# A change to a kernel

A Trainium2 kernel in Tile for eight cores. Each change is traced through the code before it is run; then its result is given, and at the end why.

## The inputs

From the reference program:

~~~python
D_MODEL = 2048
BATCH = 1
SEQ = 1024
DEPTH = 1
D_MIX = D_MODEL
POOL_WIDTH = D_MIX // 2
N_POOL_GROUPS = 4
POOL_GROUP_WIDTH = POOL_WIDTH // N_POOL_GROUPS
POOL_WINDOWS = (2, 4, 8, 16)
ATTN_WIDTH = D_MIX - POOL_WIDTH
HEAD_DIM = 128
N_HEADS = ATTN_WIDTH // HEAD_DIM
N_KV_HEADS = 2
HEAD_GROUP = N_HEADS // N_KV_HEADS
IDX_HEADS = 16
IDX_DIM = 64
TOPK_MAX = 256
ATTN_BLOCK = 128
N_BUCKETS = 32
MAX_DISTANCE = 128
N_GROUPS = 4
EXPERTS_PER_GROUP = 8
N_EXPERTS = N_GROUPS * EXPERTS_PER_GROUP
TOPK_EXPERTS = 2
D_EXPERT = D_MODEL // 4
MOE_BLOCK = 128
EPS = 1e-6
NEG_INF = -1e30
P_IN = (POOL_WIDTH + N_HEADS * HEAD_DIM + 2 * N_KV_HEADS * HEAD_DIM
        + IDX_HEADS * IDX_DIM + IDX_DIM + IDX_HEADS)
kernel_name = "hybrid_pool_dsa_hmoe_block"
_drawn_inputs = setup_float32
def setup_float32(seed: int = 0) -> dict:
    key = jax.random.key(0)
    ks = jax.random.split(key, 20)
    f32 = jnp.float32
    nrm = lambda k, shape, sc: jax.random.normal(k, shape, f32) * sc
    return {
        "x": nrm(ks[0], (BATCH, SEQ, D_MODEL), 1.0),
        "c": nrm(ks[1], (BATCH, D_MODEL), 1.0),
        "w_ada": nrm(ks[2], (DEPTH, D_MODEL, 6 * D_MODEL), 0.5 * D_MODEL ** -0.5),
        "b_ada": nrm(ks[3], (DEPTH, 6 * D_MODEL), 0.02),
        "g_mix": 1.0 + nrm(ks[4], (DEPTH, D_MODEL), 0.05),
        "w_in": nrm(ks[5], (DEPTH, D_MODEL, P_IN), D_MODEL ** -0.5),
        "w_pool": nrm(ks[6], (DEPTH, N_POOL_GROUPS, POOL_GROUP_WIDTH, POOL_GROUP_WIDTH), POOL_GROUP_WIDTH ** -0.5),
        "pool_scale": 1.0 + nrm(ks[7], (DEPTH, POOL_WIDTH), 0.1),
        "rel_bias": nrm(ks[8], (N_BUCKETS, N_HEADS), 0.5),
        "w_out": nrm(ks[9], (DEPTH, D_MIX, D_MODEL), D_MIX ** -0.5),
        "g_ffn": 1.0 + nrm(ks[10], (DEPTH, D_MODEL), 0.05),
        "w_group": nrm(ks[11], (DEPTH, D_MODEL, N_GROUPS), D_MODEL ** -0.5),
        "b_group": nrm(ks[12], (DEPTH, N_GROUPS), 0.01),
        "w_router": nrm(ks[13], (DEPTH, D_MODEL, N_EXPERTS), D_MODEL ** -0.5),
        "b_router": nrm(ks[14], (DEPTH, N_EXPERTS), 0.01),
        "w_gate": nrm(ks[15], (DEPTH, N_EXPERTS, D_MODEL, D_EXPERT), D_MODEL ** -0.5),
        "w_up": nrm(ks[16], (DEPTH, N_EXPERTS, D_MODEL, D_EXPERT), D_MODEL ** -0.5),
        "w_down": nrm(ks[17], (DEPTH, N_EXPERTS, D_EXPERT, D_MODEL), D_EXPERT ** -0.5),
        "g_final": 1.0 + nrm(ks[18], (D_MODEL,), 0.05),
    }
def setup_float32(seed=0):
    import zlib
    import numpy as np
    out = dict(_drawn_inputs(seed))
    spreads = {}
    factors = {'g_mix': 3.957, 'rel_bias': 4.409, 'g_ffn': 3.101, 'b_group': 8.0, 'b_router': 8.0}
    for name, (base, spread) in spreads.items():
        noise = np.random.default_rng([zlib.crc32(name.encode()), seed]).standard_normal(out[name].shape)
        drawn = base * np.exp(spread * noise) if base else spread * noise
        out[name] = __import__('jax').numpy.asarray(drawn.astype(out[name].dtype))
    for name, factor in factors.items():
        out[name] = (out[name] * factor).astype(out[name].dtype)
    return out
def setup_inputs():
    return {k: jnp.asarray(v).astype(jnp.bfloat16) for k, v in setup_float32(0).items()}
~~~

## The kernel

This version passes the check below. Parts that the changes do not touch are left out, as marked.

~~~python
import math
from contextlib import ExitStack
import numpy as np
import ml_dtypes
import concourse.bass as bass
from concourse import mybir
from concourse.libnrt import (
    PhysicalAddress,
    get_dma_mask_from_physical,
    logical_to_physical_core_id,
)
from concourse.kernels.custom_comms.mesh import (
    tile_mesh_allgather_device,
    tile_mesh_alltoall_device,
)
BF = mybir.dt.bfloat16
F32 = mybir.dt.float32
F16 = mybir.dt.float16
U32 = mybir.dt.uint32
I32 = mybir.dt.int32
ALU = mybir.AluOpType
ACT = mybir.ActivationFunctionType
X = mybir.AxisListType.X
bf16 = ml_dtypes.bfloat16
RG = [list(range(8))]
CORES = ("core_a", "core_b", "hbm")
EPS = 1e-6
NEG = -1e30
TOPK = 256
N_BISECT = 14
MP = [(0, 256), (256, 512), (768, 512), (1280, 512), (1792, 256)]
MP_AT = [(0, 0), (0, 2048), (1, 0), (1, 4096), (0, 6144)]
CAP = 128
DBG = None
def input_shard_spec():
    return {
        "x": (None, CORES, None),
        "c": (None, CORES),
        "w_ada": (None, CORES, None),
        "w_gate": (None, CORES, None, None),
        "w_up": (None, CORES, None, None),
        "w_down": (None, CORES, None, None),
    }
def _bucket_onehot():
    d = np.maximum(255 - np.arange(384), 0)
    rf = np.maximum(d, 1).astype(np.float32)
    large = 16 + (np.log(rf / np.float32(16)) / np.float32(math.log(8.0)) * np.float32(16)).astype(np.int32)
    large = np.minimum(large, 31)
    b = np.where(d < 16, d, large)
    return (np.arange(32)[:, None] == b[None, :]).astype(bf16)
def _pool_tables():
    tab = np.zeros((8, 128, 4, 2, 128), np.float32)
    t = np.arange(128)
    for pid in range(8):
        for g, w in enumerate((2, 4, 8, 16)):
# ... lines 56 to 58 left out
            W = (win * inv[None, :] - np.eye(128, dtype=np.float32))[::-1]
            tab[pid, :, g, 0] = W
            if pid > 0:
                rel = -1 - np.arange(16)
                P = (rel[:, None] > t[None, :] - w) * inv[None, :]
                tab[pid, 16 * (pid - 1):16 * pid, g, 1] = P
    return tab.reshape(8, 128, 4 * 2 * 128).astype(np.float16)
def kernel(tc, ins, outs):
    with tc.manual_schedule(engines={mybir.EngineType.PE, mybir.EngineType.SP}):
        emit(tc, ins, outs)
def emit(tc, ins, outs):
    nc = tc.nc
    V, S, PE, G, SP = nc.vector, nc.scalar, nc.tensor, nc.gpsimd, nc.sync
# ... lines 72 to 86 left out
    def dbg(name, ap):
        if DBG is None:
            return
        t = nc.dram_tensor("dbg_" + name, list(ap.shape), ap.dtype)
        G.dma_start(out=t[:], in_=ap)
    def after(inst, *deps):
        for d in deps:
            tc.add_manual_dep(inst.ins, d.ins.name, mybir.DependencyInfo(
                mybir.DependencyClass.Sync, mybir.DependencyReason.DATA), reason="issue order")
        return inst
    with tc.sbuf_pool(name="w", bufs=5) as wp, tc.sbuf_pool(name="p", bufs=1) as pool, ExitStack() as late, \
            tc.psum_pool(name="ps", bufs=2) as psb, tc.psum_pool(name="ps2", bufs=4) as pss, \
            tc.tile_pool(name="dr", bufs=1, space=bass.MemoryType.DRAM) as dr:
        def T(shape, dt, name, bufs=1, tag=None):
            return pool.tile(shape, dt, name=name, tag=tag or name, bufs=bufs)
# ... lines 102 to 105 left out
        def A1(shape, dt, name, bufs=1, tag=None):
            return pool1.tile(shape, dt, name=name, tag=tag or name, bufs=bufs)
        def A(shape, dt, name, bufs=1, tag=None):
            return cur[0].tile(shape, dt, name=name, tag=tag or name, bufs=bufs)
        def f4k(shape, dt, name):
            return A1(shape, dt, name, bufs=4, tag="f4k")
        def W(name, second=False):
            return wpools[1 if second else 0].tile([128, 8192], BF, name=name, tag="w")
        def PB(name, shape=(128, 1024), dt=F32):
            return psb.tile(list(shape), dt, name=name, tag="big")
        def PS(name, shape=(128, 512), dt=F32):
            return pss.tile(list(shape), dt, name=name, tag="sm")
        stream = []
        def bulk(out, in_, *deps):
            d = SP.dma_start(out=out, in_=in_)
            if len(stream) >= 2:
                after(d, stream[-2])
            after(d, *deps)
            stream.append(d)
            return d
        def bulk2(*args, **kw):
            for _ in bulk2_steps(*args, **kw):
                pass
        def bulk2_steps(out, in_, n, *deps, first=(), each=None):
            ends = (0, 4, 10, 16) if each else (0, 6, 11, 16) if n == 16 else range(n + 1)
            for i in range(len(ends) - 1):
                s = slice(ends[i], ends[i + 1])
                bulk(out[:, s], in_[:, s], *(next(each) if each else first if i == 0 else deps))
                if each:
                    yield
        cT = T([128, 2], BF, "cT")
        S.dma_start(out=cT[:], in_=ins["c"][0].rearrange("(k p) -> p k", p=128), allow_slow_non_contiguous=True)
# ... lines 138 to 140 left out
        S.dma_start(out=pidc[:], in_=d_pid[bass.ds(pid, 1)].rearrange("o p f -> (o p) f"))
        identf, antif = pidc[:, 32:160], pidc[:, 160:288]
        bias_rows = T([128, 128], BF, "bias_rows")
        G.dma_start(out=bias_rows[0:96, :], in_=ins["b_ada"][0].rearrange("(r f) -> r f", f=128))
        G.dma_start(out=bias_rows[96:112, :], in_=ins["g_mix"][0].rearrange("(r f) -> r f", f=128))
        G.dma_start(out=bias_rows[112:128, :], in_=ins["g_ffn"][0].rearrange("(r f) -> r f", f=128))
        cb = T([128, 512], BF, "cb")
        S.dma_start(out=cb[:], in_=d_cbf[:])
        ident, J, triu_t, ones_t = (cb[:, i * 128:(i + 1) * 128] for i in range(4))
        wa = {}
        def load_ada(s, *deps):
            t = W(f"wada{s}")
            wv = t[:].rearrange("p (h k n) -> p h k n", h=2, k=2)
            src = ins["w_ada"][0].rearrange("(k p) n -> p k n", p=128)
            for h in range(4):
                c0 = s * 4096 + h * 1024
                bulk(wv[:, h // 2, :, (h % 2) * 1024:(h % 2 + 1) * 1024], src[:, :, c0:c0 + 1024], *(deps if h == 2 else ()))
            wa[s] = wv
        load_ada(0, xb_dma)
        def win_chunk(name, c0, n, *deps):
            t = W(name)
            v = t[:, 0:16 * n].rearrange("p (k n) -> p k n", k=16)
            bulk2(v, ins["w_in"][0].rearrange("(k p) n -> p k n", p=128)[:, :, c0:c0 + n], 16, *deps)
            return v
        cf = T([128, 2], F32, "cf")
        V.tensor_copy(out=cf[:], in_=cT[:])
        ce = T([128, 2], F32, "ce")
        V.tensor_scalar(out=ce[:], in0=cf[:], scalar1=-1.0, scalar2=80.0, op0=ALU.mult, op1=ALU.min)
        S.activation(out=ce[:], in_=ce[:], func=ACT.Exp)
        V.tensor_scalar(out=ce[:], in0=ce[:], scalar1=1.0, scalar2=None, op0=ALU.add)
        V.reciprocal(out=ce[:], in_=ce[:])
        sil = T([128, 2], F32, "sil")
        V.tensor_tensor(out=sil[:], in0=cf[:], in1=ce[:], op=ALU.mult)
        silb = T([128, 2, 2], BF, "silb")
        V.tensor_copy(out=silb[:, :, 0], in_=sil[:])
        V.tensor_tensor(out=silb[:, :, 1], in0=sil[:], in1=silb[:, :, 0], op=ALU.subtract)
        modT = T([128, 96], F32, "modT")
        def mod_section(slot0, nslots, mid=None):
            n = nslots * 32
            src = T([128, n], F32, f"mod_src{slot0}")
            for s in range(slot0, slot0 + nslots):
                ps = PB(f"ps_mod{s}", (128, 64))
                for ct in range(32):
                    for k in range(2):
                        PE.matmul(ps[:, 2 * ct:2 * ct + 2],
                                  lhsT=wa[s][:, ct // 16, k, (ct % 16) * 128:(ct % 16 + 1) * 128],
                                  rhs=silb[:, k, :], start=(k == 0), stop=(k == 1))
                last = V.tensor_reduce(out=src[:, (s - slot0) * 32:(s - slot0 + 1) * 32],
                                       in_=ps[:].rearrange("p (c two) -> p c two", two=2), axis=X, op=ALU.add)
                yield
            allp = A1([128, 8, n], F32, f"mod_all{slot0}", tag="mod_all")
            c0 = slot0 * 32
            tile_mesh_allgather_device(tc, allp[:], src[:], "R p f -> S p R f", replica_groups=RG, stream="mod")
            if mid is not None:
                mid()
            yield last
            V.tensor_reduce(out=modT[:, c0:c0 + n], in_=allp[:].rearrange("p r c -> p c r"), axis=X, op=ALU.add)
            V.tensor_tensor(out=modT[:, c0:c0 + n], in0=modT[:, c0:c0 + n], in1=bT[:, c0:c0 + n], op=ALU.add)
        def bias_columns():
            psT = PS("ps_bias", (128, 128), BF)
            PE.transpose(psT[:], bias_rows[:], ident)
            V.tensor_copy(out=bT[:], in_=psT[:])
        bT = T([128, 128], F32, "bT")
        mhalf = T([128, 1], F32, "mhalf")
        G.memset(mhalf[:], -0.5)
        def rsqrt(ss, name):
            v = T([128, 1], F32, f"v_{name}")
            y = T([128, 1], F32, f"r_{name}")
            G.tensor_scalar(out=v[:], in0=ss, scalar1=1.0 / 2048, scalar2=EPS, op0=ALU.mult, op1=ALU.add)
            G.tensor_tensor(out=y[:], in0=v[:], in1=mhalf[:], op=ALU.pow)
            return y
        def warm(n):
            ps = PB("ps_warm", (128, 512))
            for i in range(n):
                PE.matmul(ps[:], lhsT=cb[:, 0:128], rhs=cb[:], start=(i == 0), stop=(i == n - 1))
        m0 = mod_section(0, 1, bias_columns)
        next(m0)
        mod0 = next(m0)
        xn_t = W("xn")
        xn = xn_t[:].bitcast(F32)[:, 0:2048]
        ss1 = T([128, 1], F32, "ss1")
        S.activation(out=xn, in_=xb[:], func=ACT.Square, accum_out=ss1[:])
        r1 = rsqrt(ss1[:], "1")
        for i in range(2):
            V.tensor_scalar(out=xn[:, i * 1024:(i + 1) * 1024], in0=xb[:, i * 1024:(i + 1) * 1024], scalar1=r1[:],
                            scalar2=None, op0=ALU.mult)
        hhi = A1([128, 16, 128], BF, "hhi")
        hlo = A1([128, 16, 128], BF, "hlo")
        xts = []
        for q in range(0, 16, 4):
# ... lines 231 to 234 left out
        warm(9)
        next(m0, None)
        sh1 = modT[:, 0:16]
        a1 = T([128, 16], F32, "a1")
        V.scalar_tensor_tensor(out=a1[:], in0=modT[:, 16:32], scalar=1.0, in1=bT[:, 96:112], op0=ALU.add, op1=ALU.mult)
# ... lines 240 to 254 left out
        def proj_steps(ps, wv, n, act_t, cut=16, cs=slice(None)):
            order = [(t, k) for ks in (range(cut), range(cut, 16)) for t in act_t for k in ks]
            for i, (t, k) in enumerate(order):
                PE.matmul(ps[:, 0:n], lhsT=t[:, k, :], rhs=wv[:, k, cs], start=(i == 0), stop=(i == len(order) - 1))
                yield
        def proj(wv, n, psname, act_t=(hhi, hlo)):
            ps = PS(psname)
            for _ in proj_steps(ps, wv, n, act_t):
                pass
            return ps
        d_win = ins["w_in"][0].rearrange("(k p) n -> p k n", p=128)
        wB_t = A1([128, 16, 80], BF, "winB", tag="oh")
        wC0_t = W("winC0")
        wC = [wC0_t[:].rearrange("p (k n) -> p k n", k=16)]
        for i in range(4):
            bulk(wC[0][:, 4 * i:4 * i + 4], d_win[:, 4 * i:4 * i + 4, 2560:3072], *((mod0,) if i == 1 else ()))
        bulk(wB_t[:], d_win[:, :, 3584:3664])
        wC.append(win_chunk("winC1", 3072, 512))
# ... lines 273 to 286 left out
        def zero_table(*deps):
            n = MP[len(d_T)][1]
            t = dr.tile([1152, n], BF, name=f"d_T{len(d_T)}")
            bulk(t[0:1024, :].rearrange("(a p) f -> p a f", p=128), zer[:, 0:n].unsqueeze(1).to_broadcast([128, 8, n]), *deps)
            d_T.append(t)
        for q in range(3):
# ... lines 293 to 295 left out
        for _ in range(16):
            next(c0_steps)
        psB = proj(wB_t[:], 80, "psB")
        kif = A1([128, 144], F32, "kif")
        kif_i = S.copy(out=kif[:, 0:64], in_=psB[:, 0:64])
        S.copy(out=kif[:, 64:144], in_=psB[:, 0:80])
        wi = kif[:, 128:144]
        for _ in range(8):
            next(c0_steps)
        psKi = PS("psKi", (128, 128))
        PE.transpose(psKi[:], kif[:, 0:128], antif)
        payi = A1([128, 256], BF, "payi")
        S.copy(out=payi[:, 0:128], in_=psKi[:])
        V.tensor_tensor(out=payi[:, 128:256], in0=psKi[:], in1=payi[:, 0:128], op=ALU.subtract)
        kvi = A1([128, 8, 256], BF, "kvi", tag="kvi")
        tile_mesh_allgather_device(tc, kvi[:], payi[:], "R p f -> S p R f", replica_groups=RG, stream="kvi")
        for _ in c0_steps:
            pass
        oh = A1([32, 384], BF, "ohb")
        after(G.dma_start(out=oh[:], in_=d_oh[:]), kif_i)
        farb = T([128, 8], BF, "farb")
        after(G.dma_start(out=farb[:], in_=ins["rel_bias"][31:32, :].to_broadcast([128, 8])), kif_i)
        relb = T([32, 8], BF, "relb")
        after(G.dma_start(out=relb[:], in_=ins["rel_bias"][:]), kif_i)
        poolw = A1([128, 4, 2, 128], F16, "poolw")
        after(G.dma_start(out=poolw[:].rearrange("p a b c -> p (a b c)"),
                          in_=d_pool[bass.ds(pid, 1)].rearrange("o p f -> (o p) f")), kif_i)
        wpool = A1([128, 4, 2, 256], BF, "wpool")
        after(G.dma_start(out=wpool[:], in_=ins["w_pool"][0].rearrange("g (k p) d -> p g k d", p=128)), kif_i)
        psc_r = T([8, 128], BF, "psc_r")
        after(G.dma_start(out=psc_r[:], in_=ins["pool_scale"][0].rearrange("(r f) -> r f", f=128)), kif_i)
        wr = T([128, 16, 36], BF, "wr")
        after(G.dma_start(out=wr[:, :, 0:4], in_=ins["w_group"][0].rearrange("(k p) n -> p k n", p=128),
                          allow_slow_non_contiguous=True), kif_i)
        after(G.dma_start(out=wr[:, :, 4:36], in_=ins["w_router"][0].rearrange("(k p) n -> p k n", p=128),
                          allow_slow_non_contiguous=True), kif_i)
        rbb = T([128, 36], BF, "rbb")
        after(G.dma_start(out=rbb[:, 0:4], in_=ins["b_group"][0:1, :].to_broadcast([128, 4])), kif_i)
        after(G.dma_start(out=rbb[:, 4:36], in_=ins["b_router"][0:1, :].to_broadcast([128, 32])), kif_i)
        qin = f4k([128, 16, 2, 64], BF, "qin")
        qiT = A1([128, 16, 128], BF, "qiT")
        def qi_evac(ps, half):
            pv = ps[:].rearrange("p (h d) -> p h d", h=8)
            S.copy(out=qin[:, half * 8:half * 8 + 8, 0, :], in_=pv)
            V.tensor_tensor(out=qin[:, half * 8:half * 8 + 8, 1, :], in0=pv,
                            in1=qin[:, half * 8:half * 8 + 8, 0, :], op=ALU.subtract)
        def qi_transposes(half):
            q = half * 8
            ps = PS(f"psqi{q}", (128, 1024), BF)
            for j in range(8):
                PE.transpose(ps[:, j * 128:(j + 1) * 128], qin[:, q + j].rearrange("p a b -> p (a b)"), ident)
            S.copy(out=qiT[:, q:q + 8, :].rearrange("p a b -> p (a b)"), in_=ps[:])
        qi_evac(psC0, 0)
        awi = T([128, 16], F32, "awi")
        swi = T([128, 16], F32, "swi")
        S.activation(out=awi[:], in_=wi, func=ACT.Abs)
        S.activation(out=swi[:], in_=wi, func=ACT.Sign)
        kvt = A([128, 8, 1024], BF, "kvt")
        u16 = A1([128, 1024], F16, "u16")
        halo = A1([128, 1024], F16, "halo", tag="kvi")
        h16 = A1([128, 16, 128], F16, "h16")
        G.tensor_tensor(out=h16[:], in0=hhi[:], in1=hlo[:], op=ALU.add)
        qhi = A([128, 8, 128], BF, "qhi")
        qlo = A([128, 8, 128], BF, "qlo")
        modT_late = {}
        def lo_of(dst, ps, hv, name):
            t = A1([128, 512], F32, name, tag="uf", bufs=2)
            S.copy(out=t[:], in_=ps)
            G.tensor_tensor(out=dst, in0=t[:], in1=hv, op=ALU.subtract)
        def kv_exchange(pay, vhl, kf):
            psV = PS("psV")
            PE.matmul(psV[:], lhsT=J, rhs=vhl[:], start=True, stop=True)
            S.copy(out=pay[:, 512:1024], in_=psV[:])
            psK = PS("psK", (128, 256))
            for j in range(2):
                PE.transpose(psK[:, j * 128:(j + 1) * 128], kf[:, j * 128:(j + 1) * 128], antif)
            kT = f4k([128, 256], F32, "kT")
            payv = pay[:, 0:512].rearrange("p (a two b) -> p a two b", a=2, two=2)
            S.copy(out=payv[:, :, 0, :], in_=psK[:].rearrange("p (a b) -> p a b", a=2))
            S.copy(out=kT[:], in_=psK[:])
            G.tensor_tensor(out=payv[:, :, 1, :], in0=kT[:].rearrange("p (a b) -> p a b", a=2), in1=payv[:, :, 0, :],
                            op=ALU.subtract)
            tile_mesh_allgather_device(tc, kvt[:], pay[:], "R p f -> S p R f", replica_groups=RG, stream="kvt")
        def work():
            psA = PS("psA")
            yield from proj_steps(psA, wA, 512, (hhi, hlo))
            pay = A1([128, 1024], BF, "pay")
            kf = f4k([128, 512], F32, "kf")
            S.copy(out=kf[:], in_=psA[:])
            vhl = f4k([128, 512], BF, "vhl")
            S.copy(out=vhl[:, 0:256], in_=psA[:, 256:512])
            G.tensor_tensor(out=vhl[:, 256:512], in0=kf[:, 256:512], in1=vhl[:, 0:256], op=ALU.subtract)
            gbias = f4k([8, 384], BF, "gbias")
            pg = PS("ps_gb")
            PE.matmul(pg[0:8, 0:384], lhsT=relb[:], rhs=oh[:], start=True, stop=True)
            S.copy(out=gbias[:], in_=pg[0:8, 0:384])
            G.dma_start(out=d_g[:], in_=gbias[:])
            G.tensor_copy(out=far[:], in_=farb[:])
            base = d_g[0:1, 0:1]
            G.dma_start(out=near[:], in_=bass.AP(base.tensor, base.offset, [[1, 128], [384, 8], [1, 256]]))
            yield
            for half in range(2):
                ps = PS(f"psG{half}")
                for m, _ in enumerate(proj_steps(ps, wG[half], 512, (h16,))):
                    if half == 0 and m == 12:
                        kv_exchange(pay, vhl, kf)
                    yield
                S.copy(out=u16[:, half * 512:(half + 1) * 512], in_=ps[:])
            tile_mesh_allgather_device(tc, halo[:], u16[0:16], "R p f -> S (R p) f", replica_groups=RG, stream="halo")
            qf = f4k([128, 1024], F32, "qf")
            for half in range(2):
                ps = PS(f"psE{half}")
                yield from proj_steps(ps, wE[half], 512, (hhi, hlo))
                S.mul(out=qf[:, half * 512:(half + 1) * 512], in_=ps[:], mul=float(128 ** -0.5))
            for _ in range(3):
                next(m1)
                yield
            for q in range(0, 8, 4):
                ps = PS(f"psqT{q}")
                for j in range(4):
                    PE.transpose(ps[:, j * 128:(j + 1) * 128], qf[:, (q + j) * 128:(q + j + 1) * 128], identf)
                hv = qhi[:, q:q + 4, :].rearrange("p a b -> p (a b)")
                S.copy(out=hv, in_=ps[:])
                lo_of(qlo[:, q:q + 4, :].rearrange("p a b -> p (a b)"), ps[:], hv, f"qf{q}")
                yield
        d_g = dr.tile([8, 384], BF, name="d_g")
        far = T([128, 8], F32, "far")
        near = A([128, 8, 256], BF, "near")
        a2 = T([128, 16], F32, "a2")
        sh2 = modT[:, 48:64]
        g1b = T([128, 2, 16], BF, "g1b")
        def row_over_partitions(ps, hl, k0, n):
            for j in range(n):
                for i in range(2):
                    PE.matmul(ps[:, j * 128:(j + 1) * 128], lhsT=hl[:, i, k0 + j:k0 + j + 1].to_broadcast([128, 128]),
                              rhs=ident, start=(i == 0), stop=(i == 1))
        g2b = T([128, 2, 16], BF, "g2b")
        wrs = T([128, 2, 16, 36], BF, "wrs")
        lgc = T([128, 36], F32, "lgc")
        def late_mod():
            V.scalar_tensor_tensor(out=a2[:], in0=modT[:, 64:80], scalar=1.0, in1=bT[:, 112:128], op0=ALU.add, op1=ALU.mult)
            V.tensor_copy(out=g1b[:, 0], in_=modT[:, 32:48])
            V.tensor_tensor(out=g1b[:, 1], in0=modT[:, 32:48], in1=g1b[:, 0], op=ALU.subtract)
            wrf = f4k([128, 16, 36], F32, "wrf")
            V.tensor_tensor(out=wrf[:], in0=wr[:], in1=a2[:].unsqueeze(2).to_broadcast([128, 16, 36]), op=ALU.mult)
            S.copy(out=wrs[:, 0], in_=wrf[:])
            V.tensor_tensor(out=wrs[:, 1], in0=wrf[:], in1=wrs[:, 0], op=ALU.subtract)
            V.tensor_copy(out=g2b[:, 0], in_=modT[:, 80:96])
            V.tensor_tensor(out=g2b[:, 1], in0=modT[:, 80:96], in1=g2b[:, 0], op=ALU.subtract)
            shb = T([128, 2, 16], BF, "shb")
            V.tensor_copy(out=shb[:, 0], in_=sh2)
            V.tensor_tensor(out=shb[:, 1], in0=sh2, in1=shb[:, 0], op=ALU.subtract)
            psc_l = PS("ps_lgc", (128, 36))
            for i in range(2):
                for k in range(16):
                    PE.matmul(psc_l[:], lhsT=shb[:, i, k:k + 1].to_broadcast([128, 128]), rhs=wr[:, k, :],
                              start=(i == 0 and k == 0), stop=(i == 1 and k == 15))
            V.tensor_tensor(out=lgc[:], in0=psc_l[:], in1=rbb[:], op=ALU.add)
        m1 = mod_section(1, 2)
        filler = work()
        def fill(n):
            for _ in range(n):
                if next(filler, 0) == 0:
                    return False
            return True
        psC1 = PS("psC1")
        c1_steps = proj_steps(psC1, wC[1], 512, (hhi, hlo))
        for n, _ in enumerate(c1_steps):
            if n == 12:
                qi_transposes(0)
        qi_evac(psC1, 1)
        score = A1([128, 1024], F32, "score")
        keyf = f4k([128, 1024], F32, "keyf")
        G.iota(keyf[:], pattern=[[1, 1024]], base=0, channel_multiplier=0, allow_small_or_imprecise_dtypes=True)
        for h in range(16):
            if h == 3:
                qi_transposes(1)
            ps = PB(f"ps_sc{h}")
            for b in range(2):
                for i in range(2):
                    PE.matmul(ps[:, b * 512:(b + 1) * 512], lhsT=qiT[:, h, :],
                              rhs=kvi[:, 4 * b:4 * b + 4, i * 128:i * 128 + 128],
                              start=(i == 0), stop=(i == 1))
            rl = f4k([128, 1024], F32, f"rl{h}")
            S.activation(out=rl[:], in_=ps[:], func=ACT.Relu, scale=awi[:, h:h + 1])
            if h == 0:
                V.tensor_scalar(out=score[:], in0=rl[:], scalar1=swi[:, 0:1], scalar2=None, op0=ALU.mult)
            else:
                V.scalar_tensor_tensor(out=score[:], in0=rl[:], scalar=swi[:, h:h + 1], in1=score[:],
                                       op0=ALU.mult, op1=ALU.add)
            fill(1)
        dbg("score", score[:])
        Mp = A([128, 1152], BF, "M")
        G.memset(Mp[:, 0:128], 0.0)
        M = Mp[:, 128:1152]
        def top_k():
            hi_t = T([128, 1], F32, "hi_t")
            lo_t = T([128, 1], F32, "lo_t")
            V.tensor_reduce(out=lo_t[:], in_=score[:], axis=X, op=ALU.min)
            V.tensor_scalar(out=keyf[:], in0=keyf[:], scalar1=pidc[:, 0:1], scalar2=NEG, op0=ALU.is_gt, op1=ALU.mult)
            V.tensor_tensor(out=score[:], in0=score[:], in1=keyf[:], op=ALU.add)
            V.tensor_reduce(out=hi_t[:], in_=score[:], axis=X, op=ALU.max)
            cntj = f4k([128, 1024], F32, "cntj")
            cnt = T([128, 1], F32, "cnt")
            stp = T([128, 1], F32, "stp")
            mid = T([128, 1], F32, "mid")
            wid = T([128, N_BISECT + 1], F32, "wid")
            V.tensor_tensor(out=hi_t[:], in0=hi_t[:], in1=lo_t[:], op=ALU.subtract)
            V.tensor_scalar(out=wid[:], in0=pidc[:, 2:3 + N_BISECT], scalar1=hi_t[:], scalar2=None, op0=ALU.mult)
            V.tensor_tensor(out=mid[:], in0=lo_t[:], in1=wid[:, 0:1], op=ALU.add)
            yield
            for it in range(N_BISECT):
                w1 = wid[:, it + 1:it + 2]
                V.tensor_scalar(out=cntj[:], in0=score[:], scalar1=mid[:], scalar2=0.0, op0=ALU.is_ge, op1=ALU.add,
                                accum_out=cnt[:])
                V.tensor_scalar(out=stp[:], in0=cnt[:], scalar1=float(TOPK), scalar2=wid[:, it:it + 1], op0=ALU.is_ge,
                                op1=ALU.mult)
                V.scalar_tensor_tensor(out=mid[:], in0=stp[:], scalar=w1, in1=mid[:], op0=ALU.subtract, op1=ALU.add)
                yield
            V.tensor_tensor(out=mid[:], in0=mid[:], in1=wid[:, N_BISECT:N_BISECT + 1], op=ALU.add)
            V.tensor_scalar(out=cntj[:], in0=score[:], scalar1=mid[:], scalar2=0.0, op0=ALU.is_ge, op1=ALU.add,
                            accum_out=cnt[:])
            low = f4k([128, 1024], F32, "low")
            V.scalar_tensor_tensor(out=low[:], in0=cntj[:], scalar=2 * NEG, in1=score[:], op0=ALU.mult, op1=ALU.add)
            m8 = T([128, 8], F32, "m8")
            V.max(out=m8[:], in_=low[:])
# ... lines 522 to 528 left out
            V.tensor_tensor(out=e8[:], in0=e8[:], in1=m8[:], op=ALU.mult)
            V.tensor_reduce(out=thr[:], in_=e8[:], axis=X, op=ALU.add)
            few = T([128, 1], F32, "few")
            after(V.tensor_scalar(out=few[:], in0=pidc[:, 0:1], scalar1=float(TOPK), scalar2=NEG / 2, op0=ALU.is_lt,
                                  op1=ALU.mult), last_cnt)
            V.tensor_scalar(out=thr[:], in0=thr[:], scalar1=few[:], scalar2=NEG / 2, op0=ALU.add, op1=ALU.max)
            V.tensor_scalar(out=M, in0=score[:], scalar1=thr[:], scalar2=NEG, op0=ALU.is_lt, op1=ALU.mult)
        tk_steps = top_k()
        more = True
        while more:
            next(tk_steps, None)
            more = fill(7)
        for _ in tk_steps:
            pass
# ... lines 543 to 547 left out
        V.tensor_copy(out=psc[:], in_=psP[:])
        pth = A1([128, 8, 128], F16, "pth", tag="qiT")
        def pool_windows():
            for half in range(2):
                ps = PS(f"ps_pool{half}")
                for j in range(4):
                    ct = half * 4 + j
                    g = ct // 2
                    o = ps[:, j * 128:(j + 1) * 128]
                    cs = slice(ct * 128, ct * 128 + 128)
                    PE.matmul(o, lhsT=u16[:, cs], rhs=poolw[:, g, 0, :], start=True, stop=False)
                    PE.matmul(o, lhsT=halo[:, cs], rhs=poolw[:, g, 1, :], start=False, stop=True)
                S.copy(out=pth[:, half * 4:half * 4 + 4, :].rearrange("p a b -> p (a b)"), in_=ps[:])
        def pool_project():
            for half in range(2):
                ps = PS(f"ps_wp{half}")
                for j in range(4):
                    ct = half * 4 + j
                    g, dh = ct // 2, ct % 2
                    o = ps[:, j * 128:(j + 1) * 128]
                    for kk in range(2):
                        PE.matmul(o, lhsT=wpool[:, g, kk, dh * 128:dh * 128 + 128], rhs=pth[:, 2 * g + kk, :],
                                  start=(kk == 0), stop=(kk == 1))
                for j in range(4):
                    V.tensor_scalar(out=mix[:, half * 4 + j, :], in0=ps[:, j * 128:(j + 1) * 128],
                                    scalar1=psc[:, half * 4 + j:half * 4 + j + 1], scalar2=None, op0=ALU.mult)
        of = A([128, 1024], F32, "of")
        ident16 = T([128, 128], F16, "ident16")
        G.tensor_copy(out=ident16[:], in_=identf)
        def att_scores(h):
            g = h // 4
            eng = V if h < 2 else G
            bmp = A([128, 1152], BF, f"bm{h}", tag="bm", bufs=2)
            bm = bmp[:, 128:1152]
            near_keys = bass.ds(128 * pid, 256)
            eng.tensor_scalar(out=bm, in0=M, scalar1=far[:, h:h + 1], scalar2=None, op0=ALU.add)
            eng.tensor_tensor(out=bmp[:, near_keys], in0=near[:, h, :], in1=Mp[:, near_keys], op=ALU.add)
            ps = PB(f"ps_s{h}")
            kh, kl = [], []
            for b in range(2):
                kh.append(kvt[:, 4 * b:4 * b + 4, g * 256:g * 256 + 128])
                kl.append(kvt[:, 4 * b:4 * b + 4, g * 256 + 128:g * 256 + 256])
            o = [ps[:, b * 512:(b + 1) * 512] for b in range(2)]
            for b in range(2):
                PE.matmul(o[b], lhsT=qhi[:, h, :], rhs=kh[b], start=True, stop=False)
                PE.matmul(o[b], lhsT=qhi[:, h, :], rhs=kl[b], start=False, stop=False)
                PE.matmul(o[b], lhsT=qlo[:, h, :], rhs=kh[b], start=False, stop=True)
            nm = T([128, 1], F32, f"nm{h}", tag="nm", bufs=2)
            V.tensor_tensor_reduce(out=ps[:], in0=ps[:], in1=bm, scale=-1.0, scalar=3e38, op0=ALU.add, op1=ALU.min,
                                   accum_out=nm[:])
            P = A([128, 1024], F16, f"P{h}", tag="P", bufs=2)
            sm = T([128, 1], F32, f"sm{h}", tag="smx", bufs=2)
            S.activation(out=P[:], in_=ps[:], func=ACT.Exp, scale=-1.0, bias=nm[:], accum_out=sm[:])
            V.reciprocal(out=sm[:], in_=sm[:])
            return P, sm
        def att_pt(h, P):
            pt = PS(f"pt{h}", (128, 1024), F16)
            for j in range(8):
                PE.transpose(pt[:, j * 128:(j + 1) * 128], P[:, j * 128:(j + 1) * 128], ident16[:])
            ph = A([128, 8, 128], F16, f"ph{h}", tag="ph", bufs=2)
            phf = ph[:].rearrange("p a b -> p (a b)")
            S.copy(out=phf[:, 0:384], in_=pt[:, 0:384])
            V.tensor_copy(out=phf[:, 384:1024], in_=pt[:, 384:1024])
            return ph
        def att_pv(h, ph, sm):
            g = h // 4
            po = PS(f"po{h}", (128, 128))
            for j in range(8):
                for i in range(2):
                    PE.matmul(po[:], lhsT=ph[:, j, :], rhs=kvt[:, j, 512 + i * 256 + g * 128:640 + i * 256 + g * 128],
                              start=(j == 0 and i == 0), stop=(j == 7 and i == 1))
            V.tensor_scalar(out=of[:, h * 128:(h + 1) * 128], in0=po[:], scalar1=sm[:], scalar2=None, op0=ALU.mult)
        def o_transpose(q):
            ps = PS(f"ps_oT{q}")
            for j in range(4):
                PE.transpose(ps[:, j * 128:(j + 1) * 128], of[:, (q + j) * 128:(q + j + 1) * 128], antif)
            S.copy(out=mix[:, 8 + q:12 + q, :].rearrange("p a b -> p (a b)"), in_=ps[:])
        Ps, phs = {0: att_scores(0), 1: att_scores(1)}, {}
        pool_windows()
        phs[0] = att_pt(0, Ps[0][0])
        Ps[2] = att_scores(2)
        att_pv(0, phs[0], Ps[0][1])
        phs[1] = att_pt(1, Ps[1][0])
        pool_project()
        next(m1, None)
        late_mod()
        ph1.close()
        wpools.append(late.enter_context(tc.sbuf_pool(name="w2", bufs=3, side="right", reuse_waits="tile")))
        wx, wts = {}, {}
        def load_w(name, e, second, *deps):
            t = W(f"{name}{e}", second)
            n = 4 if name == "w_down" else 16
            v = t[:].rearrange("p (k n) -> p k n", k=n)
            bulk2(v, ins[name][0, e].rearrange("(k p) n -> p k n", p=128), n, first=deps)
            wx[name, e], wts[name, e] = v, t
        for name in ("w_gate", "w_up", "w_down"):
            load_w(name, 0, True)
        for h in range(3, 8):
            Ps[h] = att_scores(h)
            att_pv(h - 2, phs[h - 2], Ps[h - 2][1])
            phs[h - 1] = att_pt(h - 1, Ps[h - 1][0])
            if h == 6:
                o_transpose(0)
        att_pv(6, phs[6], Ps[6][1])
        phs[7] = att_pt(7, Ps[7][0])
        dbg("of", of[:])
        ph2.close()
        cur[0] = late.enter_context(tc.sbuf_pool(name="pb", bufs=1, reuse_waits="tile"))
        x1 = A([128, 2048], F32, "x1")
        x1b = A([128, 2048], BF, "x1b")
        ss2 = T([128, 5], F32, "ss2")
        d_xn = dr.tile([1024, 2048], BF, name="d_xn")
        xgs = {}
        for i in range(2):
            xgs[i] = A([128, 2048], BF, f"xg{i}", tag="xg", bufs=2)
            G.memset(xgs[i][:], 0.0)
        load_w("w_gate", 1, False)
        load_w("w_up", 1, False)
        load_w("w_gate", 2, False)
        nmm = [0]
        psr = PS("psr", (128, 36))
        def x1_transposes(k0, n):
            pt = PS(f"ps_x1T{k0}")
            c = slice(0, n * 128)
            for j in range(n):
                PE.transpose(pt[:, j * 128:(j + 1) * 128], x1[:, (k0 + j) * 128:(k0 + j + 1) * 128], identf)
            th = A([128, 4, 128], BF, f"th{k0}", tag="th", bufs=2)
            tl = A([128, 4, 128], BF, f"tl{k0}", tag="tl", bufs=2)
            thf = th[:].rearrange("p a b -> p (a b)")
            S.copy(out=thf[:, c], in_=pt[:, c])
            V.tensor_tensor(out=tl[:].rearrange("p a b -> p (a b)")[:, c], in0=pt[:, c], in1=thf[:, c], op=ALU.subtract)
            return th, tl
        def router_mm(k0, n, tt):
            th, tl = tt
            for l_, w_ in ((th, 0), (th, 1), (tl, 0)):
                for j in range(n):
                    PE.matmul(psr[:], lhsT=l_[:, j, :], rhs=wrs[:, w_, k0 + j, :], start=(nmm[0] == 0),
                              stop=(nmm[0] == 47))
                    nmm[0] += 1
        def residual(ps, c0, n, i):
            cs = slice(c0, c0 + n)
            V.tensor_tensor(out=x1[:, cs], in0=ps[:, 0:n], in1=gt1b[:, cs], op=ALU.mult)
            V.tensor_tensor(out=x1[:, cs], in0=x1[:, cs], in1=xb[:, cs], op=ALU.add)
            sq = A([128, 512], BF, f"sq{i}", tag="y", bufs=5)
            S.activation(out=sq[:, 0:n], in_=x1[:, cs], func=ACT.Square, accum_out=ss2[:, i:i + 1])
        def send_rows(q):
            cs = slice(q * 512, (q + 1) * 512)
            tile_mesh_allgather_device(tc, d_xn[:, cs], x1b[:, cs], "R p c -> S (R p) c", replica_groups=RG, stream=f"xn{q}")
# ... lines 696 to 698 left out
        for i, (q, o, n) in enumerate(pieces):
            c0 = q * 512 + o
            ps = PS(f"ps_wo{i}")
            for m, _ in enumerate(proj_steps(ps, wouts[q], n, (mix,), 16, slice(o, o + n))):
                if i == 0 and m == 5:
                    att_pv(7, phs[7], Ps[7][1])
                if i == 0 and m == 11:
                    o_transpose(4)
                    for j in range(2):
                        gps = PB(f"gt1_{j}")
                        row_over_partitions(gps, g1b, 8 * j, 8)
                        S.copy(out=gt1b[:, j * 1024:(j + 1) * 1024], in_=gps[:])
                if i and m == (8 if n == 512 else 14):
                    tt = x1_transposes(*prev)
                if i and m == (14 if n == 512 else 15):
                    router_mm(*prev, tt)
            residual(ps, c0, n, i)
            prev = (c0 // 128, n // 128)
            if o + n == 512:
                cs = slice(q * 512, (q + 1) * 512)
                if q < 3:
                    G.tensor_copy(out=x1b[:, cs], in_=x1[:, cs])
                else:
                    G.tensor_copy(out=x1b[:, c0 - o:c0], in_=x1[:, c0 - o:c0])
                    S.copy(out=x1b[:, c0:c0 + n], in_=x1[:, c0:c0 + n])
                if q < 3:
                    send_rows(q)
# ... lines 726 to 728 left out
        for q in range(4):
            ps = PS(f"ps_gt2{q}")
            row_over_partitions(ps, g2b, 4 * q, 4)
            S.copy(out=gt2b[:, q * 512:(q + 1) * 512], in_=ps[:])
        sst = T([128, 1], F32, "sst")
        V.tensor_reduce(out=sst[:], in_=ss2[:], axis=X, op=ALU.add)
        r2 = rsqrt(sst[:], "2")
        lg = T([128, 36], F32, "lg")
        V.scalar_tensor_tensor(out=lg[:], in0=psr[:], scalar=r2[:], in1=lgc[:], op0=ALU.mult, op1=ALU.add)
        gm = T([128, 1], F32, "gm")
        V.tensor_reduce(out=gm[:], in_=lg[:, 0:4], axis=X, op=ALU.max, negate=True)
        ohn = T([128, 4], F32, "ohn")
        V.tensor_scalar(out=ohn[:], in0=lg[:, 0:4], scalar1=gm[:], scalar2=0.0, op0=ALU.add, op1=ALU.is_lt)
        elm = T([128, 4, 8], F32, "elm")
        V.scalar_tensor_tensor(out=elm[:], in0=ohn[:].unsqueeze(2).to_broadcast([128, 4, 8]), scalar=NEG,
                               in1=lg[:, 4:36].rearrange("p (g e) -> p g e", g=4), op0=ALU.mult, op1=ALU.add)
        elmf = elm[:].rearrange("p g e -> p (g e)")
        e_top = T([128, 8], F32, "e_top")
        V.max(out=e_top[:], in_=elmf)
        sel = T([128, 32], BF, "sel")
        V.tensor_scalar(out=sel[:], in0=elmf, scalar1=e_top[:, 1:2], scalar2=None, op0=ALU.is_ge)
# ... lines 750 to 759 left out
        S.activation(out=gex[:], in_=lg[:, 0:4], func=ACT.Exp, bias=gm[:], accum_out=pg[:])
        ge_e = T([128, 32], F32, "ge_e")
        e2 = T([128, 1], F32, "e2")
        S.activation(out=e2[:], in_=e_top[:, 1:2], func=ACT.Exp, bias=nm1[:])
        S.activation(out=ge_e[:], in_=elmf, func=ACT.Exp, bias=nm1[:])
        V.tensor_scalar(out=e2[:], in0=e2[:], scalar1=1.0, scalar2=pg[:], op0=ALU.add, op1=ALU.mult)
        V.reciprocal(out=e2[:], in_=e2[:])
        gates = T([128, 8, 5], F32, "gates")
        V.tensor_copy(out=gates[:, :, 4:5], in_=r2[:].unsqueeze(1).to_broadcast([128, 8, 1]))
        gates_i = V.scalar_tensor_tensor(out=gates[:, :, 0:4], in0=ge_e[:].rearrange("p (a b) -> p a b", a=8), scalar=e2[:],
                               in1=sel[:].rearrange("p (a b) -> p a b", a=8), op0=ALU.mult, op1=ALU.mult)
# ... lines 771 to 776 left out
        wu2_steps = bulk2_steps(wx["w_up", 2], ins["w_up"][0, 2].rearrange("(k p) n -> p k n", p=128), 16,
                                each=(gdeps.pop(0) for _ in range(3)))
        next(wu2_steps)
        next(wu2_steps)
        prow = pidc[:, 1:2]
        slot_i = T([128, 128], I32, "slot_i")
        G.iota(slot_i[:], pattern=[[1, 128]], base=1, channel_multiplier=0)
        slotf = T([128, 128], BF, "slotf")
        G.tensor_copy(out=slotf[:], in_=slot_i[:])
# ... lines 786 to 788 left out
        for b in range(8):
            G.memset(info[:, b, :, 1], float(128 * b - 4096))
        G.tensor_copy(out=info[:, :, :, 0], in_=prow.unsqueeze(2).to_broadcast([128, 8, 4]))
        for i in range(3):
            k = 4 - (1 << i)
# ... lines 794 to 802 left out
        V.scalar_tensor_tensor(out=posf, in0=psd[:], scalar=1.0, in1=mskf, op0=ALU.add, op1=ALU.mult)
        G.tensor_copy(out=info[:, :, :, 2], in_=gall)
        G.tensor_tensor(out=info[:, :, :, 3], in0=gall, in1=info[:, :, :, 2], op=ALU.subtract)
        r2s = gall5[:, :, 4:5].to_broadcast([128, 8, 4])
        G.tensor_copy(out=info[:, :, :, 4], in_=r2s)
        info_i = G.tensor_tensor(out=info[:, :, :, 5], in0=r2s, in1=info[:, :, :, 4], op=ALU.subtract)
        cnt_i = T([1, 5], I32, "cnt_i")
        def count():
            V.tensor_copy(out=cnt_i[:, 0:4], in_=pscnt[0:1, :])
            V.tensor_reduce(out=cnt_i[:, 4:5], in_=pscnt[0:1, :], axis=X, op=ALU.max)
        def overflow(bigs, small):
            engines = (mybir.EngineType.PE, mybir.EngineType.Activation, mybir.EngineType.DVE, mybir.EngineType.Pool,
# ... lines 815 to 828 left out
            with tc.If(most > CAP):
                with tc.For_i(0, 4, 1) as e:
                    V.tensor_copy(out=posr[:].unsqueeze(2), in_=pos[:, :, bass.ds(e, 1)])
                    V.tensor_copy(out=o_inf[:].unsqueeze(2), in_=info[:, :, bass.ds(e, 1), :])
                    n_e = nc.values_load(cnt_i[:, bass.ds(e, 1)], engines=engines, min_val=0, max_val=1024)
# ... lines 834 to 942 left out
        def gate(e, ht):
            ps = PS(f"ps_g{e}")
            w = wx["w_gate", e]
            order = [(f, k) for f in range(4) for k in range(16)]
            if e == 0:
                order = [(f, k) for j in range(8) for k in (j, 8 + j) for f in range(4)]
            for i, (f, k) in enumerate(order):
                PE.matmul(ps[:, f * 128:(f + 1) * 128], lhsT=w[:, k, f * 128:(f + 1) * 128],
                          rhs=ht[:, k, :], start=(i == 0), stop=(i == 63))
            sgs[e] = A([128, 512], F32, f"sg{e}", tag="sg", bufs=1)
            S.activation(out=sgs[e][:], in_=ps[:], func=ACT.Silu)
        def up(e, ht):
            w = wx["w_up", e]
            ats[e] = A([128, 4, 128], BF, f"at{e}", tag="at", bufs=2)
            for j in range(2):
                ps = PS(f"ps_u{e}{j}", (128, 256))
                for i in range(32):
                    f, k = i // 16, i % 16
                    PE.matmul(ps[:, f * 128:(f + 1) * 128], lhsT=w[:, k, (2 * j + f) * 128:(2 * j + f + 1) * 128],
                              rhs=ht[:, k, :], start=(i == 0), stop=(i == 31))
                V.tensor_tensor(out=ats[e][:, 2 * j:2 * j + 2, :].rearrange("p a b -> p (a b)"), in0=ps[:],
                                in1=sgs[e][:, j * 256:(j + 1) * 256], op=ALU.mult)
        def down(e, q, ps=None, fs=range(4)):
# ... lines 966 to 978 left out
        def downs(e):
            part = [down(e, q, None, range(2)) for q in range(2)]
            for q in range(5):
                if q < 2:
                    down(e, q, part[q], range(2, 4))
                else:
                    down(e, q)
                yield q
# ... lines 987 to 1011 left out
        for _ in downs(2):
# ... lines 1013 to 1037 left out
        V.tensor_reduce(out=sst3[:], in_=ss3[:], axis=X, op=ALU.add)
# ... lines 1039 to 1062 left out
~~~

## The check

Each version is built for the chip and then run in the instruction-level simulator with its race detector on. The run must end, and the outputs must be finite and agree with the reference within bounds. A version can fail by a data race, a semaphore race, a deadlock, NaN or inf, wrong values, a read of memory that it has not written, or a refusal by the build. The simulator fills memory that was never written with NaN and refuses most reads of bytes that still belong to an earlier tile. Tile gives a tile its slot at its first write; tiles of one tag take their slots in the order in which the code first writes them, while other ready work may be reordered; a deadlock over slots is found when the kernel is built.

## Change 1, to the kernel above

~~~diff
--- before.py
+++ after.py
@@ -185,8 +185,13 @@
                         PE.matmul(ps[:, 2 * ct:2 * ct + 2],
                                   lhsT=wa[s][:, ct // 16, k, (ct % 16) * 128:(ct % 16 + 1) * 128],
                                   rhs=silb[:, k, :], start=(k == 0), stop=(k == 1))
-                last = V.tensor_reduce(out=src[:, (s - slot0) * 32:(s - slot0 + 1) * 32],
-                                       in_=ps[:].rearrange("p (c two) -> p c two", two=2), axis=X, op=ALU.add)
+                o = src[:, (s - slot0) * 32:(s - slot0 + 1) * 32]
+                if slot0 == 0:
+                    last = V.tensor_reduce(out=o, in_=ps[:].rearrange("p (c two) -> p c two", two=2), axis=X, op=ALU.add)
+                else:
+                    two = T([128, 32, 2], F32, f"mod_two{s}")
+                    S.copy(out=two[:].rearrange("p c two -> p (c two)"), in_=ps[:])
+                    last = G.tensor_tensor(out=o.unsqueeze(2), in0=two[:, :, 0:1], in1=two[:, :, 1:2], op=ALU.add)
                 yield
             allp = A1([128, 8, n], F32, f"mod_all{slot0}", tag="mod_all")
             c0 = slot0 * 32
@@ -359,7 +364,7 @@
         qlo = A([128, 8, 128], BF, "qlo")
         modT_late = {}
         def lo_of(dst, ps, hv, name):
-            t = A1([128, 512], F32, name, tag="uf", bufs=2)
+            t = A1([128, 512], F32, name, tag="uf")
             S.copy(out=t[:], in_=ps)
             G.tensor_tensor(out=dst, in0=t[:], in1=hv, op=ALU.subtract)
         def kv_exchange(pay, vhl, kf):
@@ -407,9 +412,6 @@
                 ps = PS(f"psE{half}")
                 yield from proj_steps(ps, wE[half], 512, (hhi, hlo))
                 S.mul(out=qf[:, half * 512:(half + 1) * 512], in_=ps[:], mul=float(128 ** -0.5))
-            for _ in range(3):
-                next(m1)
-                yield
             for q in range(0, 8, 4):
                 ps = PS(f"psqT{q}")
                 for j in range(4):
@@ -417,6 +419,9 @@
                 hv = qhi[:, q:q + 4, :].rearrange("p a b -> p (a b)")
                 S.copy(out=hv, in_=ps[:])
                 lo_of(qlo[:, q:q + 4, :].rearrange("p a b -> p (a b)"), ps[:], hv, f"qf{q}")
+                yield
+            for _ in range(3):
+                next(m1)
                 yield
         d_g = dr.tile([8, 384], BF, name="d_g")
         far = T([128, 8], F32, "far")
@@ -445,6 +450,8 @@
             shb = T([128, 2, 16], BF, "shb")
             V.tensor_copy(out=shb[:, 0], in_=sh2)
             V.tensor_tensor(out=shb[:, 1], in0=sh2, in1=shb[:, 0], op=ALU.subtract)
+            return shb
+        def logit_constants(shb):
             psc_l = PS("ps_lgc", (128, 36))
             for i in range(2):
                 for k in range(16):
@@ -465,6 +472,7 @@
                 qi_transposes(0)
         qi_evac(psC1, 1)
         score = A1([128, 1024], F32, "score")
+        score2 = A1([128, 1024], F32, "score2")
         keyf = f4k([128, 1024], F32, "keyf")
         G.iota(keyf[:], pattern=[[1, 1024]], base=0, channel_multiplier=0, allow_small_or_imprecise_dtypes=True)
         for h in range(16):
@@ -478,12 +486,13 @@
                               start=(i == 0), stop=(i == 1))
             rl = f4k([128, 1024], F32, f"rl{h}")
             S.activation(out=rl[:], in_=ps[:], func=ACT.Relu, scale=awi[:, h:h + 1])
-            if h == 0:
-                V.tensor_scalar(out=score[:], in0=rl[:], scalar1=swi[:, 0:1], scalar2=None, op0=ALU.mult)
+            eng, acc = (G, score2) if h % 4 == 1 else (V, score)
+            if h < 2:
+                eng.tensor_scalar(out=acc[:], in0=rl[:], scalar1=swi[:, h:h + 1], scalar2=None, op0=ALU.mult)
             else:
-                V.scalar_tensor_tensor(out=score[:], in0=rl[:], scalar=swi[:, h:h + 1], in1=score[:],
-                                       op0=ALU.mult, op1=ALU.add)
-            fill(1)
+                eng.scalar_tensor_tensor(out=acc[:], in0=rl[:], scalar=swi[:, h:h + 1], in1=acc[:],
+                                         op0=ALU.mult, op1=ALU.add)
+        V.tensor_tensor(out=score[:], in0=score[:], in1=score2[:], op=ALU.add)
         dbg("score", score[:])
         Mp = A([128, 1152], BF, "M")
         G.memset(Mp[:, 0:128], 0.0)
@@ -576,12 +585,11 @@
         G.tensor_copy(out=ident16[:], in_=identf)
         def att_scores(h):
             g = h // 4
-            eng = V if h < 2 else G
             bmp = A([128, 1152], BF, f"bm{h}", tag="bm", bufs=2)
             bm = bmp[:, 128:1152]
             near_keys = bass.ds(128 * pid, 256)
-            eng.tensor_scalar(out=bm, in0=M, scalar1=far[:, h:h + 1], scalar2=None, op0=ALU.add)
-            eng.tensor_tensor(out=bmp[:, near_keys], in0=near[:, h, :], in1=Mp[:, near_keys], op=ALU.add)
+            V.tensor_scalar(out=bm, in0=M, scalar1=far[:, h:h + 1], scalar2=None, op0=ALU.add)
+            V.tensor_tensor(out=bmp[:, near_keys], in0=near[:, h, :], in1=Mp[:, near_keys], op=ALU.add)
             ps = PB(f"ps_s{h}")
             kh, kl = [], []
             for b in range(2):
@@ -630,7 +638,7 @@
         phs[1] = att_pt(1, Ps[1][0])
         pool_project()
         next(m1, None)
-        late_mod()
+        shb = late_mod()
         ph1.close()
         wpools.append(late.enter_context(tc.sbuf_pool(name="w2", bufs=3, side="right", reuse_waits="tile")))
         wx, wts = {}, {}
@@ -646,6 +654,8 @@
             Ps[h] = att_scores(h)
             att_pv(h - 2, phs[h - 2], Ps[h - 2][1])
             phs[h - 1] = att_pt(h - 1, Ps[h - 1][0])
+            if h == 4:
+                logit_constants(shb)
             if h == 6:
                 o_transpose(0)
         att_pv(6, phs[6], Ps[6][1])
~~~

### Trace

1. The diff, in order.
   - `mod_section`: for `slot0 == 1`, ScalarE copies PSUM `ps` to a new `mod_two{s}` (256 B per partition, twice), and GpSimd adds the pair into `src`.
   - `lo_of`: tag `uf` goes from two slots to one.
   - `work`: the three `next(m1)` move behind the two `psqT` groups.
   - `late_mod` returns `shb`; `logit_constants(shb)` takes the `ps_lgc` matmuls and the write of `lgc`.
   - `score2`, 4096 B, is new in `A1`.
   - Score loop: h = 1, 5, 9, 13 go to GpSimd and `score2`; `fill(1)` goes; a final add follows.
   - `att_scores`: both mask instructions are always on VectorE.
   - `logit_constants(shb)` is called at h == 4.

2. `mod_section`, operands. `ps` is `PB(..., (128, 64))`; `two[:].rearrange("p c two -> p (c two)")` is [128, 64]. `o.unsqueeze(2)` is [128, 32, 1], as are `two[:, :, 0:1]` and `two[:, :, 1:2]`. Does GpSimd touch PSUM? The Trainium skill's PSUM page forbids that, but `two` comes from `T`, an SBUF pool, and `src` does too; the PSUM read is `S.copy`. All 64 columns of `ps` are written by 32 pairs of matmuls, so the copy reads only written words.

3. Sections s = 1 and 2 write `src[:, 0:32]` and `src[:, 32:64]`, n = 64, before the allgather reads `src[:]`. The two `two` tiles carry different names, hence different tags. m1 has yields after s = 1, after s = 2 and at `yield last`; three `next(m1)` in `work` reach that third one, and `next(m1, None)` after `pool_project()` performs the reduction into `modT`. `late_mod()` follows it, so `modT[:, 32:96]` is written before `a2`, `g1b` and `shb` read it.

4. Moving m1 behind `psqT`. Could the PE order meet a weight slot cycle? Between the old and new places stand only transposes of `qf` and their evacuations, which take no `W` tile. `qf` is written by `S.mul` before both. The `big` slots see `ps_sc14`, `ps_sc15`, then `ps_mod1`, `ps_mod2`, then `ps_s0`: each is released by its ScalarE or VectorE reader, none of which waits on a later PE instruction.

5. `uf` with one slot. `qf0`: `S.copy` writes t, GpSimd reads t and `qhi`, writes `qlo`. `qf4` then takes the same slot after that read. The GpSimd read depends on nothing behind `qf4`, so the slot returns. Only waiting time is added. Whether a left-out line uses the tag `uf` cannot be seen.

6. Score loop by hand. h = 0: `h % 4 == 1` false, VectorE `tensor_scalar` writes all of `score`. h = 1: GpSimd `tensor_scalar` writes all 1024 columns of `score2`. h = 2, 3, 4: VectorE accumulates to `score`. h = 5: GpSimd accumulates into `score2`, which h = 1 wrote. h = 13 is the last GpSimd trip, h = 15 the last VectorE trip. Then `score += score2`. Each head is added exactly once, and no read precedes its write. The summation order changes only fp32 rounding.

7. Is GpSimd's in-place chain ordered? The GpSimd page warns that consecutive Pool instructions are no barrier when partitions cross cores; here every lane reads its own partition, and Tile emits the waits. The operands `rl`, `swi`, `score2` are SBUF. Is `scalar_tensor_tensor` allowed on GpSimd? The Trainium skill does not say either way for this instruction; printed lines run `tensor_scalar` and `tensor_tensor` there. This stays a residual build risk.

8. `f4k` slots, four. `keyf` holds one until the first `next(tk_steps)`, whose `score + keyf` is its last read. The sixteen `rl` tiles rotate through the rest; each is released by one reader on VectorE or GpSimd. GpSimd's slower read of rl1 delays a slot and closes no loop, since that read needs only `swi`, rl1 and a free `score2`.

9. Removing `fill(1)` shifts work into the `fill(7)` loop. Yields of `work`: 32 (psA), 1, 32 (psG), 64 (psE), 2, 3, total 134. Calls: 19 full ones take 133; the twentieth meets the end after the 134th and returns False, so all work is emitted. `top_k` has 15 printed yields and thus ends during the loop or in the `for _ in tk_steps` after it.

10. Slots in that loop: `cntj` is written from the second `next` and stays to `low`. `kf`, `vhl`, `gbias` follow at the 33rd work step, within the fifth `fill(7)` (steps 29–35): four live tiles. `kT` needs a fifth? Its first write follows the `psV` matmul, the last reader of `vhl`; `gbias` is released by its DMA to `d_g`. A slot therefore returns without `kT`. `qf` starts at about step 98, long after `kf` was read by the `psK` transposes. `low` comes with `cntj` and `qf` live. No cycle.

11. `halo` shares tag `kvi`. The last reads of `kvi` are the score matmuls at h = 15; the halo exchange is emitted after them. Weights: PE finishes `wC[1]`, then scores, which need `kvi` and `qiT`, then `wA`. Even before the edit score 0 stood ahead of the first `wA` matmul. Loads in the left-out part cannot be checked singly; their dependency handles must already exist when written.

12. PSUM `sm` tiles, four slots: `psqi8` at h = 3 is evacuated by `S.copy`; `psA` now opens later, so pressure falls.

13. `att_scores` on VectorE. `bm` writes columns 128..1151; `near_keys` for pid = 0 is 0..255, for pid = 7 is 896..1151: inside 1152. `Mp[:, 0:128]` was zeroed by memset. VectorE already used that dynamic slice for h < 2, so `pid` exists there. `near` and `Mp` both start at partition 0, so the quadrant hazard does not arise. `bm` has two slots, released by `tensor_tensor_reduce`.

14. `logit_constants` at h == 4 follows `ph1.close()`. Does it touch a closed tile? `shb`, `wr`, `rbb`, `lgc` are all `T` tiles; `wrf`, the `f4k` one, stays in `late_mod`. `ps_lgc` gets one group of 32 matmuls, starting at i = 0, k = 0 and stopping at i = 1, k = 15. `lgc` is first read at `lg`, well after. `shb` is bound by `shb = late_mod()`.

15. Space: 4096 − 2048 + 512 = 2560 B more per partition at the early phase; later only the 512 B of `T` remain. The total cannot be formed with pools left out.

16. Weighing: every access traced is written before it is read and every slot returns. The riskiest new access is `score2`, fed by GpSimd and read by VectorE; `eng.tensor_scalar(out=acc[:]...)` at h = 1 and the tracked final add close it. The remaining risks are a build refusal for space or for the GpSimd `scalar_tensor_tensor`. The forecast is a pass.

Verdict before the run: it passes the check (chance of passing: 77 in 100).

### Result

The version was refused by the build.

~~~text
ValueError: I-611: Engine Pool is invalid for TensorScalarPtr instruction. Must be DVE. A scalar_tensor_tensor runs only on the Vector engine (DVE), and the compiler refuses the program. Use nc.vector.scalar_tensor_tensor
~~~

## Trying a fix

Step 7 left this fault open as a build risk. At h = 5, 9 and 13 `eng` is `G`, so `eng.scalar_tensor_tensor` becomes the Pool TensorScalarPtr that I-611 refuses. GpSimd must keep its share through `tensor_scalar` on `rl`, then `tensor_tensor` into `score2`; no other printed call is affected.

~~~diff
--- before.py
+++ after.py
@@ -490,7 +490,10 @@
             if h < 2:
                 eng.tensor_scalar(out=acc[:], in0=rl[:], scalar1=swi[:, h:h + 1], scalar2=None, op0=ALU.mult)
+            elif h % 4 == 1:
+                G.tensor_scalar(out=rl[:], in0=rl[:], scalar1=swi[:, h:h + 1], scalar2=None, op0=ALU.mult)
+                G.tensor_tensor(out=acc[:], in0=acc[:], in1=rl[:], op=ALU.add)
             else:
-                eng.scalar_tensor_tensor(out=acc[:], in0=rl[:], scalar=swi[:, h:h + 1], in1=acc[:],
-                                         op0=ALU.mult, op1=ALU.add)
+                V.scalar_tensor_tensor(out=acc[:], in0=rl[:], scalar=swi[:, h:h + 1], in1=acc[:],
+                                       op0=ALU.mult, op1=ALU.add)
         V.tensor_tensor(out=score[:], in0=score[:], in1=score2[:], op=ALU.add)
         dbg("score", score[:])
~~~

Both new GpSimd forms already stand in the kernel that passes: the masks of `att_scores` use them from h = 2 on. The product is written in place over `rl`, so no tile or byte is added, and its `f4k` slot returns after the add. Signs are +1, -1 or 0, so the product is exact. What remains is a fault that the refusal hid: the space for `score2`, or an order of weights and slots that rests on left-out lines. A pass is likelier. Chance of passing: 77 in 100.

The patched version passed the check.

The run confirms that the fault is cured for the check: the program builds, `score2` fits, and no slot or order fault lay behind the refusal. The patched version was not run on a chip. GpSimd keeps its four heads; given up is the fused form, so h = 5, 9 and 13 take two Pool instructions each. Issuing these heads on `V` would also avoid this refusal, at the cost of that part of the change; that form was not run.

## Why change 1 failed

The rule that decides the case is the build's: a `scalar_tensor_tensor` has no form on GpSimd, whatever its operands. The call at h = 1 was legal, since it was a plain `tensor_scalar`. Before the change the loop wrote `V.scalar_tensor_tensor` with the engine fixed, and that protected these lines; the variable `eng` took the protection away.

On a chip. The build refuses this version, so no program exists and nothing reaches a chip.

The trace in hindsight. Step 7 reached the deciding call, asked "Is `scalar_tensor_tensor` allowed on GpSimd?", and left it as "a residual build risk". It set beside it that `tensor_scalar` and `tensor_tensor` run on `G`, though neither shows that the fused form with a scalar and two tensor inputs has a Pool version. Step 16 named the refusal among the remaining risks and still forecast a pass, which is false.

The printed code gave a strong sign: every visible `scalar_tensor_tensor` of the passing kernel is on `V` (`a1`, `a2`, `score`, `mid`, `low`, `posf`, `lg`, `elm`, `gates`), while the change puts three on GpSimd for the first time. The Trainium skill's VectorE page lists the operation in its account of Vector instructions; that too is a sign, not a ban.

Step 8 omits `qin`, also of tag `f4k`. It holds a slot until `qi_transposes(1)` at h == 3, so the first `rl` tiles have two slots besides `keyf`. No cycle follows from this.

The counts of steps 9 and 15, 134 yields and 2560 B, hold on recount.

To carry over. When a change moves an instruction to another engine through a variable such as `eng`, list each method called on it for each engine value; a `scalar_tensor_tensor` that lands on GpSimd is refused by the build, even where `tensor_scalar` and `tensor_tensor` are accepted there.
